# FFN Strassen-style block products: one PSUM tensor, adjacent Y/Z banks with a fused two-bank subtraction, norm sums served inside the FFN loop, and half of the q evacuation moved to VectorE

A Trainium2 kernel in raw Bass for eight cores, reviewed for correctness before it was run.

## The reference

~~~python
import jax, jax.numpy as jnp
from jax import lax
import numpy as np
D_MODEL = 1024
BATCH = 8
SEQ = 4096
DEPTH = 2
CHUNK = 64
GLA_HEADS = 4
KEY_WIDTH = D_MODEL // 2
VAL_WIDTH = D_MODEL
HEAD_K = KEY_WIDTH // GLA_HEADS
HEAD_V = VAL_WIDTH // GLA_HEADS
GATE_RANK = 16
GATE_TAU = 16.0
CONV_CH = D_MODEL
CONV_WIDTH = 3
FFN_HIDDEN = -(-8 * D_MODEL // (3 * 256)) * 256
IN_WIDTH = 2 * KEY_WIDTH + 2 * VAL_WIDTH + GATE_RANK + 3 * CONV_CH + 2 * D_MODEL
NORM_EPS = 1e-6
kernel_name = "gla_shortconv_gated_hybrid"
def _split_points():
    sizes = (KEY_WIDTH, KEY_WIDTH, VAL_WIDTH, VAL_WIDTH, GATE_RANK,
             CONV_CH, CONV_CH, CONV_CH, D_MODEL, D_MODEL)
    return tuple(int(v) for v in np.cumsum(sizes)[:-1])
def rmsnorm(x, g):
    xf = x.astype(jnp.float32)
    y = xf * lax.rsqrt(jnp.mean(xf * xf, axis=-1, keepdims=True) + NORM_EPS)
    return (y * g.astype(jnp.float32)).astype(x.dtype)
def gla_chunk_causal(q, k, v, log_a):
    b_sz, s_len = q.shape[0], q.shape[1]
    n_chunks = s_len // CHUNK
    def to_chunks(t):
        return t.astype(jnp.float32).reshape(b_sz, n_chunks, CHUNK, GLA_HEADS, t.shape[-1]).transpose(1, 0, 3, 2, 4)
    qc, kc, vc, lc = to_chunks(q), to_chunks(k), to_chunks(v), to_chunks(log_a)
    cum = jnp.cumsum(lc, axis=3)
    cum_end = cum[:, :, :, -1:, :]
    kd = kc * jnp.exp(cum_end - cum)
    gamma = jnp.exp(cum_end[:, :, :, 0, :])
    def step(state, inp):
        q_i, kd_i, v_i, g_i = inp
        state = g_i[..., None] * state + jnp.einsum('bhlk,bhlv->bhkv', kd_i, v_i)
        o_i = jnp.einsum('bhlk,bhkv->bhlv', q_i, state)
        return state, o_i
    s0 = jnp.zeros((b_sz, GLA_HEADS, HEAD_K, HEAD_V), jnp.float32)
    _, o = lax.scan(step, s0, (qc, kd, vc, gamma))
    return o.transpose(1, 0, 3, 2, 4).reshape(b_sz, s_len, GLA_HEADS, HEAD_V)
def causal_depthwise_conv(u, w, bias):
    rhs = w.astype(u.dtype)[:, None, :]
    y = lax.conv_general_dilated(u, rhs, window_strides=(1,), padding=[(CONV_WIDTH - 1, 0)],
                                 dimension_numbers=('NWC', 'WIO', 'NWC'),
                                 feature_group_count=u.shape[-1])
    return y + bias.astype(u.dtype)
def setup_inputs(seed: int = 0) -> dict:
    key = jax.random.key(seed)
    ks = jax.random.split(key, 20)
    def nrm(k, shape, scale):
        return jax.random.normal(k, shape, jnp.float32) * scale
    def gain(k, shape):
        return 1.0 + 0.02 * jax.random.normal(k, shape, jnp.float32)
    return {
        "x": nrm(ks[0], (BATCH, SEQ, D_MODEL), 1.0),
        "norm1_g": gain(ks[1], (DEPTH, D_MODEL)),
        "w_in": nrm(ks[2], (DEPTH, D_MODEL, IN_WIDTH), D_MODEL ** -0.5),
        "w_fg2": nrm(ks[3], (DEPTH, GATE_RANK, KEY_WIDTH), GATE_RANK ** -0.5),
        "b_fg": nrm(ks[4], (DEPTH, KEY_WIDTH), 0.01),
        "gla_norm_g": gain(ks[5], (DEPTH, HEAD_V)),
        "w_oa": nrm(ks[6], (DEPTH, VAL_WIDTH, D_MODEL), VAL_WIDTH ** -0.5),
        "conv_w": nrm(ks[7], (DEPTH, CONV_WIDTH, CONV_CH), CONV_WIDTH ** -0.5),
        "conv_b": nrm(ks[8], (DEPTH, CONV_CH), 0.01),
        "w_ob": nrm(ks[9], (DEPTH, CONV_CH, D_MODEL), CONV_CH ** -0.5),
        "w_o": nrm(ks[10], (DEPTH, D_MODEL, D_MODEL), D_MODEL ** -0.5),
        "norm2_g": gain(ks[11], (DEPTH, D_MODEL)),
        "w_ffn_gate": nrm(ks[12], (DEPTH, D_MODEL, FFN_HIDDEN), D_MODEL ** -0.5),
        "w_ffn_up": nrm(ks[13], (DEPTH, D_MODEL, FFN_HIDDEN), D_MODEL ** -0.5),
        "w_ffn_down": nrm(ks[14], (DEPTH, FFN_HIDDEN, D_MODEL), FFN_HIDDEN ** -0.5),
        "final_g": gain(ks[15], (D_MODEL,)),
    }
def reference(x, norm1_g, w_in, w_fg2, b_fg, gla_norm_g, w_oa, conv_w, conv_b, w_ob, w_o,
              norm2_g, w_ffn_gate, w_ffn_up, w_ffn_down, final_g):
    b_sz, s_len, _ = x.shape
    split_pts = _split_points()
    for l in range(DEPTH):
        h = rmsnorm(x, norm1_g[l])
        proj = jnp.einsum('bsd,de->bse', h, w_in[l])
        q, k, v, r, fz, gb_in, gc_in, cx, ga, gb = jnp.split(proj, split_pts, axis=-1)
        fg = jnp.einsum('bsr,rk->bsk', fz, w_fg2[l]) + b_fg[l]
        log_a = jax.nn.log_sigmoid(fg.astype(jnp.float32)) / GATE_TAU
        qh = q.reshape(b_sz, s_len, GLA_HEADS, HEAD_K) * (HEAD_K ** -0.5)
        kh = k.reshape(b_sz, s_len, GLA_HEADS, HEAD_K)
        vh = v.reshape(b_sz, s_len, GLA_HEADS, HEAD_V)
        ah = log_a.reshape(b_sz, s_len, GLA_HEADS, HEAD_K)
        o = gla_chunk_causal(qh, kh, vh, ah)
        o = o * lax.rsqrt(jnp.mean(o * o, axis=-1, keepdims=True) + NORM_EPS) * gla_norm_g[l].astype(jnp.float32)
        o = o.reshape(b_sz, s_len, VAL_WIDTH).astype(x.dtype) * jax.nn.silu(r)
        y_a = jnp.einsum('bsv,vd->bsd', o, w_oa[l])
        conv = causal_depthwise_conv(gc_in * cx, conv_w[l], conv_b[l])
        y_b = jnp.einsum('bsc,cd->bsd', gb_in * conv, w_ob[l])
        mix = jax.nn.sigmoid(ga) * y_a + jax.nn.sigmoid(gb) * y_b
        x = x + jnp.einsum('bsd,de->bse', mix, w_o[l])
        h2 = rmsnorm(x, norm2_g[l])
        hid = jax.nn.silu(jnp.einsum('bsd,df->bsf', h2, w_ffn_gate[l])) * jnp.einsum('bsd,df->bsf', h2, w_ffn_up[l])
        x = x + jnp.einsum('bsf,fd->bsd', hid, w_ffn_down[l])
    return rmsnorm(x, final_g)
~~~

## The kernel before

This version passed the check below.

Parts that the change does not touch are left out, as marked.

~~~python
import itertools
import numpy as np
import concourse.bass as bass
import concourse.mybir as mybir
from concourse.bass_utils import run_bass_kernel_spmd
from contextlib import ExitStack
F32 = mybir.dt.float32
BF16 = mybir.dt.bfloat16
AF = mybir.ActivationFunctionType
ALU = mybir.AluOpType
D = 1024
KC = 8
T = 512
NTS = 4
DEPTH = 2
FF = 2816
NFC = 22
EPS = 1e-6
NW = {"mix": 4, "ffn": 5}
WSLOT = {"mix": 5120, "ffn": 3584}
NPAIR = 11
GQ = 22
PIECE = 256
NPIECE = 66
# ... lines 25 to 29 left out
class Trk:
    def __init__(self, nc, es):
# ... lines 32 to 36 left out
        for n, h in (("pe", nc.tensor), ("act", nc.scalar), ("dve", nc.vector),
                     ("pool", nc.gpsimd), ("sp", nc.sync)):
            self.E[n] = _Eng(n, h, es.enter_context(nc.semaphore("s_" + n)))
    def newsem(self, name):
        return [self.es.enter_context(self.nc.semaphore(name)), 0]
# ... lines 42 to 77 left out
    def op(self, en, R, W, f):
# ... lines 79 to 82 left out
        self.record(R, W, (e.sem, e.cnt, en))
    def mms(self, W, mms):
        e = self.E["pe"]
        ev = (e.sem, e.cnt + 1, "pe")
# ... lines 87 to 122 left out
PROD = ["M3", "M4", "M5", "M2", "M1", "M7", "M6"]
WSUM = {"M7": 0, "M6": 1, "M2": 2, "M1": 3, "M5": 4, "M4": 5, "M3": 6}
HSUM = {"M5": 0, "M2": 1, "M1": 2, "M3": 3, "M4": 4, "M6": 5, "M7": 6}
PH = [("mix", 0), ("ffn", 0), ("mix", 1), ("ffn", 1)]
BLOCKS = {"mix": _mixer_blocks(), "ffn": _ffn_blocks()}
MIXSIZE = [128 * b[1] * b[2] for b in BLOCKS["mix"]]
def build_nc(S):
    NT = S // T
    nc = bass.Bass("TRN2", target_bir_lowering=False)
    din = lambda n, s: nc.dram_tensor(n, s, F32, kind="ExternalInput").ap()
# ... lines 133 to 138 left out
    y_d = nc.dram_tensor("y", [NT, 128, KC * T], F32, kind="ExternalOutput").ap()
    xs_d = nc.dram_tensor("xs", [NT, 128, KC * T], F32).ap()
    scr = {}
    for l in range(DEPTH):
        for bi, b in enumerate(BLOCKS["mix"]):
            scr[("mix", l, bi)] = nc.dram_tensor("sc_mix%d_%s" % (l, b[0]), [128, b[1] * b[2]], BF16).ap()
        for q in range(GQ):
            scr[("gu", l, q)] = nc.dram_tensor("sc_gu%d_%d" % (l, q), [128, 28 * 128], BF16).ap()
        scr[("dn", l)] = nc.dram_tensor("sc_dn%d" % l, [128, 7, 44 * 128], BF16).ap()
    h2_d = nc.dram_tensor("h2", [DEPTH, NT, 128, KC * T], BF16).ap()
# ... lines 149 to 151 left out
    with ExitStack() as es:
        tk = Trk(nc, es)
        op, mms, dma = tk.op, tk.mms, tk.dma
        sb = lambda n, s, d: es.enter_context(nc.sbuf_tensor("sb_" + n, s, d))
# ... lines 156 to 173 left out
        AW = 26656
# ... lines 175 to 177 left out
        span = {}
        def carve(shape, dt, mode, keys, split=False):
            n = int(np.prod(shape))
            w = n if dt == F32 else n // 2
# ... lines 182 to 191 left out
        R1 = lambda n, a: [(n, i) for i in range(a)]
        qT = carve([4, T], BF16, "mix", R1("qT", 4), True)
        fza = carve([T], F32, "mix", ["fza"])
        eb = [carve([T], F32, "mix", ["eb%d" % i]) for i in range(2)]
        kd = carve([NTS, 512], BF16, "mix", R1("kd", NTS), True)
        grs = carve([NTS, 1024], BF16, "mix", R2("grs", NTS, 2), True)
        ogtok = [carve([512], BF16, "mix", [("og", i, j) for j in range(2)], True) for i in range(2)]
        spb = carve([4, T + 4], F32, "mix", R1("spb", 4), True)
        v_s = carve([NTS, 1024], BF16, "mix", R2("v", NTS, 2), True)
        S32 = [carve([4, 256], F32, "mix", [("S32", i, j) for j in range(4)], True) for i in range(2)]
        S16 = [carve([2, 256], BF16, "mix", [("S16", i)]) for i in range(4)]
        at_og = ao[0]
        ogT = carve([KC, T], BF16, "mix", [("ogT", i, j, k) for i in range(NTS) for j in range(2) for k in range(2)])
        junk = carve([256], BF16, "mix", ["junk"])
        pin = carve([4, PIECE], F32, "mix", ["pin"])
        pout = carve([7, PIECE], BF16, "mix", R1("pout", 7), True)
        ub = [carve([T + 2], F32, "mix", [("ub", i)]) for i in range(2)]
        for i in range(2):
            m_, a_, b_ = span[("ub", i)]
            span[("ubh", i)], span[("ub", i)] = (m_, a_, a_ + 2), (m_, a_ + 2, b_)
        tmp = [carve([T], F32, "mix", [("tmp", i)]) for i in range(4)]
        at_gbc = ao[0]
        gbcT = carve([KC, T], BF16, "mix", R1("gbcT", KC), True)
        tga = carve([KC, T], BF16, "mix", R1("ga", KC), True)
        tgb = carve([KC, T], BF16, "mix", R1("gb", KC), True)
        ao[0] = at_og
        dec = carve([4, T], F32, "mix", R1("dec", 4), True)
        ao[0] = at_gbc
        kdT = carve([4, T], BF16, "mix", R1("kdT", 4), True)
        mixT = v_s.rearrange("p a b -> p (a b)").rearrange("p (a b) -> p a b", a=KC)
        ao[0] = 0
        hs = [carve([4, T], BF16, "ffn", [("hs", m)]) for m in range(5)]
        c21 = carve([T], F32, "ffn", ["c21"])
        bt = [carve([2, T], BF16, "ffn", [("bt", i, j) for j in range(2)], True) for i in range(2)]
        ho = [carve([7, T], BF16, "ffn", [("ho", c, i) for i in range(7)], True) for c in range(NPAIR)]
        ao[0] = 0
        xT.append(carve([KC, T], F32, "fx", [("xT", 2, kc) for kc in range(KC)], True))
        ao[0] = span[("ho", 9, 0)][1]
        h27 = carve([KC, T], BF16, "fh", [("h27", kc) for kc in range(KC)], True)
        ring = wring[:, :].bitcast(F32)
        at_s3 = NW["ffn"] * WSLOT["ffn"] // 2
        s3, c12 = (ring[:, at_s3 + i * T:at_s3 + (i + 1) * T] for i in range(2))
        gt = [hT[i // 2][:, 4 - 4 * (i // 2) + 2 * (i % 2):6 - 4 * (i // 2) + 2 * (i % 2), :].rearrange("p a b -> p (a b)").bitcast(F32)
              for i in range(4)]
        for k, (m, a, b) in span.items():
            tk.alias[k] = [k2 for k2, (m2, a2, b2) in span.items() if (m2 != m or k2[0] != k[0]) and a < b2 and a2 < b]
        other = {}
        for i in range(4):
            for kc in range(2):
                other[("hT", i // 2, 4 - 4 * (i // 2) + 2 * (i % 2) + kc)] = [("gt", i)]
            other[("gt", i)] = [("hT", i // 2, 4 - 4 * (i // 2) + 2 * (i % 2) + kc) for kc in range(2)]
        slot = {(k, i): (i * WSLOT[k], (i + 1) * WSLOT[k]) for k in NW for i in range(NW[k])}
        slot["s3"], slot["c12"] = ((2 * at_s3 + 2 * i * T, 2 * at_s3 + 2 * (i + 1) * T) for i in range(2))
        meets = {a: [b for b in slot if b[0] != a[0] and slot[a][0] < slot[b][1] and slot[b][0] < slot[a][1]] for a in slot}
        named = lambda a: a if a in ("s3", "c12") else ("ws",) + a
        other.update({named(a): [named(b) for b in meets[a]] for a in slot})
        tk.alias.update(other)
        pb = [es.enter_context(nc.psum_tensor("pb%d" % i, [128, 512], F32)) for i in range(8)]
        BK = lambda i: ("bank", i)
        ring, ri = [list(range(8))], [0]
        def set_ring(l):
            ring[0], ri[0] = l, 0
        def bank():
            b = ring[0][ri[0] % len(ring[0])]
            ri[0] += 1
            return b
        pkc = lambda c: pk[:, c:c + 1]
        steps = [(p, t) for p in range(4) for t in range(NT if PH[p][0] == "mix" else NT // 2)]
        seq, tail = [], []
        for s, (p, t) in enumerate(steps):
# ... lines 262 to 271 left out
        wst = {"next": 0, "free": {k: [(k, i) for i in range(NW[k])] for k in NW}, "live": set(), "loaded": {}, "cur": 0, "kind": "mix"}
        wsem = {a: tk.newsem("ws_%s%d" % a) for a in slot if isinstance(a, tuple)}
        stsem = [tk.newsem("st%d" % i) for i in range(NW["mix"])]
        fsem = [tk.newsem("fs%d" % i) for i in range(NW["mix"])]
        def issue_loads(most=99):
            while wst["next"] < len(seq) and most > 0:
                most -= 1
                j = wst["next"]
                s, bi = seq[j]
                k, l = PH[steps[s][0]]
                ok = [a for a in wst["free"][k] if not any(b in wst["live"] for b in meets[a])
                      and not (a == ("mix", 3) and wst["kind"] == "ffn")]
                if not ok:
                    break
                a = ok[0]
# ... lines 287 to 326 left out
        NPS = 6
# ... lines 328 to 342 left out
        def prep_jobs(l):
# ... lines 344 to 370 left out
            for i in range(NPIECE):
# ... lines 372 to 374 left out
                for _ in range(5):
                    yield lambda: None
        def mm(out, lhsT, rhs, first, last):
            return lambda pe: pe.matmul(out, lhsT, rhs, start=first, stop=last)
        def fm_group(b, w, wk, col0, rhsT, rkeys, m=128, nk=KC):
            mms([BK(b)], [(mm(pb[b][0:m, :], w[:, kc, col0:col0 + m], rhsT[:, kc, :], kc == 0, kc == nk - 1),
                           [wk] + rkeys(kc)) for kc in range(nk)])
        def fm_groups_kco(specs, rhsT, rkeys):
            e = tk.E["pe"]
            for kc in range(KC):
                for (b, w, wk, col0) in specs:
                    R = [wk] + rkeys(kc)
# ... lines 387 to 394 left out
        def tm_group(b, w, wk, ts, lhsT, lkeys):
            mms([BK(b)], [(mm(pb[b][:, :], lhsT[:, kc, ts * 128:(ts + 1) * 128], w[:, kc, :], kc == 0, kc == KC - 1),
                           [wk] + lkeys(kc)) for kc in range(KC)])
        xsem = [[tk.newsem("xl%d_%d" % (i, j)) for j in range(4)] for i in range(3)]
        osem = [[tk.newsem("xo%d_%d" % (i, j)) for j in range(2)] for i in range(2)]
        dc_of = [0, 0]
        ysem = [[tk.newsem("yo%d_%d" % (i, j)) for j in range(4)] for i in range(2)]
        def load_x(xb, t, first=False, q="sp", js=range(4)):
            src = x_d if first else xs_d
            for j in js:
                dma(q, [] if first else [("xs", t, j // 2)], [("xT", xb, 2 * j), ("xT", xb, 2 * j + 1)], xsem[xb][j],
                    lambda qq, j=j: qq.dma_start(out=xT[xb][:, 2 * j:2 * j + 2, :],
                                                 in_=src[t][:, 2 * j * T:(2 * j + 2) * T].rearrange("p (a b) -> p a b", a=2)))
        def store_x(xb, t, j, dst, key):
            dma("sp", [("xT", xb, 4 * j + i) for i in range(4)], [(key, t, j)], osem[xb][j],
                lambda q: q.dma_start(out=dst[t][:, 4 * j * T:(4 * j + 4) * T].rearrange("p (a b) -> p a b", a=4),
                                      in_=xT[xb][:, 4 * j:4 * j + 4, :]))
        def norm(xb, out_op, rest=4, gap=0):
            for j in range(4):
                i = min(j, 1)
                op("act", [("xT", xb, 2 * j), ("xT", xb, 2 * j + 1)], [("sq", i)],
                   lambda h, j=j, i=i: h.activation(out=sq[i][:], in_=xT[xb][:, 2 * j:2 * j + 2, :], func=AF.Square))
                yield
                if j:
                    op("dve", [("sq", 0), ("sq", 1)], [("sq", 0)],
                       lambda h: h.tensor_tensor(out=sq[0][:], in0=sq[0][:], in1=sq[1][:], op=ALU.add))
                yield
                for _ in range(gap):
                    yield
            op("dve", [("sq", 0)], [("sq", 0)],
               lambda h: h.tensor_tensor(out=sq[0][:, 0, :], in0=sq[0][:, 0, :], in1=sq[0][:, 1, :], op=ALU.add))
            for _ in range(rest):
                yield
            b = bank()
            mms([BK(b)], [(mm(pb[b][:, :], ones32[:, :], sq[0][:, 0, :], True, True), ["ones32", ("sq", 0)])])
            rstd_of(b)
            yield
            for kc in range(KC):
                out_op(kc)
                if gap or kc % 2:
                    yield
                for _ in range(gap):
                    yield
        def rstd_of(b, to=None, key="rstd"):
            to = rstd[:] if to is None else to
            op("act", [BK(b), "epsb"], [key, BK(b)],
               lambda h: h.activation(out=to, in_=pb[b][:, :], func=AF.Ln, bias=epsb[:, 0:1]))
            op("act", [key], [key], lambda h: h.activation(out=to, in_=to, func=AF.Exp, scale=-0.5))
        def norm_first():
            b, b2 = bank(), bank()
            def busy(n):
                mms([BK(b2)], [(mm(pb[b2][:, 0:128], ones32[:, :], ones32[:, :], True, True), ["ones32"]) for _ in range(n)])
            busy(40)
            for j in range(4):
                i = j % 2
                op("act", [("xT", 0, 2 * j)], [("sqh", i, 0)],
                   lambda h, j=j, i=i: h.activation(out=sq[i][:, 0, :], in_=xT[0][:, 2 * j, :], func=AF.Square))
                op("dve", [("xT", 0, 2 * j + 1)], [("sqh", i, 1)],
                   lambda h, j=j, i=i: h.tensor_tensor(out=sq[i][:, 1, :], in0=xT[0][:, 2 * j + 1, :], in1=xT[0][:, 2 * j + 1, :], op=ALU.mult))
                for c in range(2):
                    mms([BK(b)] if j + c == 0 else [], [(mm(pb[b][:, :], ones32[:, :], sq[i][:, c, :], j + c == 0, j + c == 4), ["ones32", ("sqh", i, c)])])
                if j < 3:
                    busy(6)
            tk.record([], [BK(b)], (tk.E["pe"].sem, tk.E["pe"].cnt, "pe"))
            rstd_of(b)
            busy(12)
            for kc in range(KC):
                op("dve", [("xT", 0, kc), "rstd", "pk"], [("hT", 0, kc)],
                   lambda h, kc=kc: h.scalar_tensor_tensor(out=hT[0][:, kc, :], in0=xT[0][:, kc, :], scalar=pkc(kc),
                                                           in1=rstd[:], op0=ALU.mult, op1=ALU.mult))
            for i in range(2):
                tk.reg[("sq", i)] = [None, {}]
                for c in range(2):
                    ev = tk.reg[("sqh", i, c)]
                    for e_ in [ev[0]] + list(ev[1].values()):
                        tk.record([("sq", i)], [], e_)
        def norm_h(xb, g0, dst, keys, rest=4, gap=0):
            def out_op(kc):
                op("dve", [("xT", xb, kc), "rstd", "pk"], [keys[kc]],
                   lambda h, kc=kc: h.scalar_tensor_tensor(out=dst[:, kc, :], in0=xT[xb][:, kc, :], scalar=pkc(g0 + kc),
                                                           in1=rstd[:], op0=ALU.mult, op1=ALU.mult))
            return norm(xb, out_op, rest, gap)
        def square_y(hf, dc):
            at = 1 if dc_of[hf] else 0
            dc_of[hf] += 1
            op("act", [("xT", hf, dc)], [("sq", hf)],
               lambda h: h.activation(out=sq[hf][:, at, :], in_=xT[hf][:, dc, :], func=AF.Square))
            if at:
                op("dve", [("sq", hf)], [("sq", hf)],
                   lambda h: h.tensor_tensor(out=sq[hf][:, 0, :], in0=sq[hf][:, 0, :], in1=sq[hf][:, 1, :], op=ALU.add))
        def sum_y(hf, to=None, key="rstd"):
            assert dc_of[hf] == KC
            dc_of[hf] = 0
            b = bank()
            mms([BK(b)], [(mm(pb[b][:, :], ones32[:, :], sq[hf][:, 0, :], True, True), ["ones32", ("sq", hf)])])
            rstd_of(b, to, key)
        def out_y(hf, t, kc, r, key, wide=4):
            op("dve", [("xT", hf, kc), key, "pk"], [("xT", hf, kc)],
               lambda h: h.scalar_tensor_tensor(out=xT[hf][:, kc, :], in0=xT[hf][:, kc, :], scalar=pkc(100 + kc),
                                                in1=r, op0=ALU.mult, op1=ALU.mult))
            if kc % wide == wide - 1:
                a = kc + 1 - wide
                dma("sp", [("xT", hf, a + i) for i in range(wide)], [("y", t, a)], osem[hf][a // 4] if wide == 4 else ysem[hf][a // 2],
                    lambda q: q.dma_start(out=y_d[t][:, a * T:(a + wide) * T].rearrange("p (a b) -> p a b", a=wide),
                                          in_=xT[hf][:, a:a + wide, :]))
        def residual(s, b, dc):
            xb = steps[s][1] % 2
            op("dve", [BK(b), ("xT", xb, dc)], [("xT", xb, dc), BK(b)],
               lambda h, b=b, dc=dc: h.tensor_tensor(out=xT[xb][:, dc, :], in0=pb[b][:, :], in1=xT[xb][:, dc, :], op=ALU.add))
            if dc % 4 == 3:
                store_x(xb, steps[s][1], dc // 4, xs_d, "xs")
        def interleave(ga, gb, nbp):
            it, a_done, b_done = 0, False, False
            while not (a_done and b_done):
                if not a_done:
                    a_done = next(ga, "end") == "end"
                for _ in range(nbp[it % len(nbp)]):
                    if not b_done:
                        b_done = next(gb, "end") == "end"
                it += 1
                yield
        def mixer(s):
# ... lines 517 to 527 left out
            def gate1():
# ... lines 529 to 532 left out
                for hh in range(4):
                    ei = hh % 2
                    op("act", [BK(bs[hh]), "nbfg"], ["eb%d" % ei, BK(bs[hh])],
                       lambda h, hh=hh, ei=ei: h.activation(out=eb[ei], in_=pb[bs[hh]][:, :], func=AF.Exp, scale=-1.0,
                                                            bias=nbfg[:, l * 4 + hh:l * 4 + hh + 1]))
                    op("act", ["eb%d" % ei], [("spb", hh)],
                       lambda h, hh=hh, ei=ei: h.activation(out=spb[:, hh, 0:T], in_=eb[ei], func=AF.Ln, bias=1.0))
            def gate2(hh):
                op("dve", [("spb", hh), "cst"], [("dec", hh)],
                   lambda h: h.tensor_tensor_scan(out=dec[:, hh, ::-1], data0=spb[:, hh, T:0:-1], data1=msk[:, ::-1], initial=0.0,
                                                  op0=ALU.add, op1=ALU.mult))
                op("dve", [("dec", hh), ("spb", hh)], [("gam", hh)],
                   lambda h: h.tensor_tensor(out=gam[:, hh, :], in0=dec[:, hh, ::64], in1=spb[:, hh, 0:T:64], op=ALU.add))
                op("act", [("dec", hh)], [("dec", hh)],
                   lambda h: h.activation(out=dec[:, hh, :], in_=dec[:, hh, :], func=AF.Exp, scale=-1.0 / 16.0))
                if hh == 3:
                    op("act", [("gam", i) for i in range(4)], [("gam", i) for i in range(4)],
                       lambda h: h.activation(out=gam[:], in_=gam[:], func=AF.Exp, scale=-1.0 / 16.0))
            def kdec(tp):
                b = bank()
                b16 = pb[b][:, :].bitcast(BF16)
                mms([BK(b)], [(lambda pe, i=i, hh=hh: pe.transpose(b16[:, i * 512 + hh * 128:i * 512 + (hh + 1) * 128],
                                                                   kdT[:, hh, (2 * tp + i) * 128:(2 * tp + i + 1) * 128], ident16[:]),
                               ["ident16", ("kdT", hh)]) for i in range(2) for hh in range(4)])
                op("act", [BK(b)], [("kd", 2 * tp), ("kd", 2 * tp + 1), BK(b)],
                   lambda h: h.activation(out=kd[:, 2 * tp:2 * tp + 2, :], in_=b16.rearrange("p (a b) -> p a b", a=2), func=AF.Copy))
            sl, wk, w = get_block("fzq")
            bs = [bank() for _ in range(5)]
            if s == 0:
                fm_groups_kco([(bs[i], w, wk, i * 128) for i in range(5)], h_, hk)
            else:
                fm_group(bs[0], w, wk, 0, h_, hk)
            op("dve", [BK(bs[0])], ["fza", BK(bs[0])], lambda h: h.tensor_copy(out=fza, in_=pb[bs[0]][:, :]))
            yield
            for hh in range(4):
                if hh == 2:
                    gate1()
                b = bs[1 + hh]
                if s:
                    fm_group(b, w, wk, 128 + hh * 128, h_, hk)
                op("act", [BK(b)], [("qT", hh), BK(b)],
                   lambda h, hh=hh, b=b: h.activation(out=qT[:, hh, :], in_=pb[b][:, :], func=AF.Copy, scale=128.0 ** -0.5))
                yield
            done_block(sl)
            def v_half(hf, after):
                sl, wk, w = get_block("v%d" % hf)
                for ts in range(NTS):
                    b = bank()
                    tm_group(b, w, wk, ts, h_, hk)
                    if (ts + hf) % 2:
                        op("act", [BK(b)], [("v", ts, hf), BK(b)],
                           lambda h, b=b, ts=ts: h.activation(out=v_s[:, ts, hf * 512:(hf + 1) * 512], in_=pb[b][:, :], func=AF.Copy))
                    else:
                        op("dve", [BK(b)], [("v", ts, hf), BK(b)],
# ... lines 587 to 592 left out
            for hh in range(4):
                b = bank()
                fm_group(b, w, wk, hh * 128, h_, hk)
                op("dve", [BK(b), ("dec", hh)], [("kdT", hh), BK(b)],
                   lambda h, b=b, hh=hh: h.tensor_tensor(out=kdT[:, hh, :], in0=pb[b][:, :], in1=dec[:, hh, :], op=ALU.mult))
                yield
            done_block(sl)
            def gen_r():
                ei = 0
                for hf in range(2):
                    sl, wk, w = get_block("r%d" % hf)
                    for ts in range(NTS):
                        b = bank()
                        tm_group(b, w, wk, ts, h_, hk)
                        ei = 1 - ei
                        op("act", [BK(b)], ["eb%d" % ei], lambda h, b=b, ei=ei: h.activation(out=eb[ei], in_=pb[b][:, :], func=AF.Sigmoid))
                        op("dve", [BK(b), "eb%d" % ei], [("grs", ts, hf), BK(b)],
                           lambda h, b=b, ts=ts, hf=hf, ei=ei: h.tensor_tensor(out=grs[:, ts, hf * 512:(hf + 1) * 512], in0=pb[b][:, :], in1=eb[ei], op=ALU.mult))
# ... lines 611 to 769 left out
        h2sem = [[tk.newsem("h2%s%d" % (n, i)) for i in range(2)] for n in ("l", "s")]
        def norm_h2(l, t, dst, keys, rest=4, gap=0):
            yield from norm_h(t % 2, gain2(l), dst, keys, rest, gap)
            dma("sp", keys, [("h2", l, t)], h2sem[1][t % 2],
# ... lines 774 to 777 left out
        def sums_h2():
            B = lambda r, c: hT[c - 1][:, 4 * (r - 1):4 * r, :]
            K = lambda r, c: [("hT", c - 1, 4 * (r - 1) + i) for i in range(4)]
# ... lines 781 to 786 left out
        def some_squares(n):
            for _ in range(n):
                if squares:
                    square_y(*squares.pop(0))
        def some_late():
            while late:
                late.pop(0)()
                yield
        def ffn(s):
            p, j = steps[s]
            l = PH[p][1]
            last = j == NT // 2 - 1
            if not late:
                set_ring(list(range(8)))
            read_to_end[0] = -1
# ... lines 802 to 810 left out
            def prod(wk, lhsT, rhs, nm, b, onto, lo, hi, n):
                fs = []
                for k in range(lo, hi):
                    r, rk = rhs(nm, k)
                    fs.append((lambda pe, r=r, k=k: pe.matmul(pb[b][:, :], lhsT(k), r, start=(k == 0 and not onto), stop=(k == n - 1),
                                                              skip_group_check=onto), [wk, rk]))
                mms([BK(b)] if lo == 0 else [], fs)
                if lo:
                    tk.record([], [BK(b)], (tk.E["pe"].sem, tk.E["pe"].cnt, "pe"))
            def add(bo, b, sk, s_, alu):
                op("dve", [sk], [BK(bo)] if bo == b else [BK(bo), BK(b)],
                   lambda h: h.tensor_tensor(out=pb[bo][:, :], in0=pb[b][:, :], in1=s_, op=alu))
            def keep(b, k, t_, func=AF.Copy):
                op("act", [], [BK(b), k], lambda h: h.activation(out=t_, in_=pb[b][:, :], func=func))
            def gate(i, b):
                keep(b, ("gt", i), gt[i], AF.Silu)
            def swiglu(pr, i, b):
                out, k = ((bt[pr % 2][:, i, :], ("bt", pr % 2, i)) if i < 2 else (ho[pr][:, 3 - i, :], ("ho", pr, 3 - i)))
                op("dve", [("gt", i)], [BK(b), k], lambda h: h.tensor_tensor(out=out, in0=pb[b][:, :], in1=gt[i], op=ALU.mult))
            def sums_ho(c):
                S, X = ho[c], bt[c % 2]
                xk = [("bt", c % 2, i) for i in range(2)]
                hk = lambda *at: [("ho", c, i) for i in at]
                op("dve", xk + hk(0, 1), hk(3, 4), lambda h: h.tensor_tensor(out=S[:, 3:5, :], in0=X, in1=S[:, 0:2, :], op=ALU.subtract))
                op("dve", hk(0, 1), hk(2), lambda h: h.tensor_tensor(out=S[:, 2, :], in0=S[:, 1, :], in1=S[:, 0, :], op=ALU.add))
                op("dve", xk + hk(0, 1), hk(5, 6), lambda h: h.tensor_tensor(out=S[:, 5:7, :], in0=X, in1=S[:, 1::-1, :], op=ALU.add))
            def onto_x(b, hf, dc):
                op("dve", [], [BK(b), ("xT", hf, dc)],
                   lambda h: h.tensor_tensor(out=xT[hf][:, dc, :], in0=xT[hf][:, dc, :], in1=pb[b][:, :], op=ALU.add))
                if l == DEPTH - 1:
                    squares.append((hf, dc))
            for q in range(GQ):
                pr, up = q // 2, q % 2
                sl, wk, w3 = get_block("%s%d" % ("gu"[up], pr))
                w = w3.rearrange("p o (h a b) -> p (o h) a b", h=2, a=7)
                four = lambda nm, b, onto, w=w, wk=wk: prod(
                    wk, lambda k: w[:, k // 2, WSUM[nm], (k % 2) * 128:(k % 2 + 1) * 128], rhs_h2, nm, b, onto, 0, 4, 4)
                W, V, Z, Y = (bank() for _ in range(4))
                out = (lambda i, b, pr=pr: swiglu(pr, i, b)) if up else gate
                four("M3", W, False)
                keep(W, "s3", s3)
                yield
                four("M4", V, False)
                add(Z, V, "s3", s3, ALU.add)
                yield
                yield from some_late()
                some_squares(2)
                four("M5", W, True)
                keep(W, "c12", c12)
                out(0, W)
                yield
                four("M2", V, True)
                keep(V, "c21", c21)
                out(1, V)
                yield
                four("M1", Z, True)
                add(Y, Z, "c12", c12, ALU.subtract)
                add(Z, Z, "c21", c21, ALU.subtract)
                yield
                def last7(four=four, out=out, Y=Y):
                    four("M7", Y, True)
                    out(2, Y)
                def last6(four=four, out=out, Z=Z, sl=sl):
                    four("M6", Z, True)
                    out(3, Z)
                    done_block(sl)
                late.extend([last7, last6])
                if up:
                    late.append(lambda pr=pr: sums_ho(pr))
            for n in range(4):
                W, V, Z, Y = (bank() for _ in range(4))
                held = {}
                def part(nm, b, onto, lo=0, hi=NPAIR, n=n, held=held):
                    if lo == 0:
                        held[nm] = get_block("d%d%s" % (n, nm))
                    sl, wk, w = held[nm]
                    prod(wk, lambda k: w[:, 0, k * 128:(k + 1) * 128], rhs_ho, nm, b, onto, lo, hi, NPAIR)
                    if hi == NPAIR:
                        done_block(sl)
                if n == 0:
                    e_ = NPAIR - 1
                    part("M3", W, False, 0, 8)
                    yield from some_late()
# ... lines 894 to 897 left out
                    part("M3", W, False, e_, NPAIR)
                    keep(W, "s3", s3)
                    part("M4", V, False, 5, NPAIR)
                    add(Z, V, "s3", s3, ALU.add)
                    yield
                else:
                    part("M3", W, False)
                    keep(W, "s3", s3)
                    yield
                    part("M4", V, False)
                    add(Z, V, "s3", s3, ALU.add)
                    yield
                    yield from some_late()
                some_squares(2)
                part("M5", W, True)
                keep(W, "c12", c12)
                yield
                part("M2", V, True)
                keep(V, "c21", c21)
                some_squares(2)
                yield
                part("M1", Z, True)
                add(Y, Z, "c12", c12, ALU.subtract)
                add(Z, Z, "c21", c21, ALU.subtract)
                onto_x(W, 1, 2 * n)
                onto_x(V, 0, 2 * n + 1)
                yield
                def last7(part=part, Y=Y, n=n):
                    part("M7", Y, True)
                    onto_x(Y, 0, 2 * n)
                def last6(part=part, Z=Z, n=n):
                    part("M6", Z, True)
                    onto_x(Z, 1, 2 * n + 1)
                    if n % 2 and l < DEPTH - 1:
                        for hf in range(2):
                            store_x(hf, 2 * j + hf, n // 2, xs_d, "xs")
                late.extend([last7, last6])
            if s == len(steps) - 1:
                op("act", ["epsb"], [("ss", 0, 0)], lambda h: h.activation(out=ss[0][:, 0:1], in_=epsb[:, 0:1], func=AF.Ln))
            if last:
                yield from some_late()
        load_x(0, 0, True, "act")
        issue_loads(1)
        epsb = sb("epsb", [128, 1], F32)
        mhalf = sb("mhalf", [128, 4], F32)
        op("dve", [], ["ones32"], lambda h: h.memset(ones32[:], 1.0 / D))
        op("dve", [], ["epsb"], lambda h: h.memset(epsb[:], EPS))
        op("dve", [], ["mhalf"], lambda h: h.memset(mhalf[:], -0.5))
        for n, t, src in (("pk", pk[:], pk_d), ("wfg", wfg[:], wfg_d), ("cst", cst[:], cst_d)):
            dma("act", [], [n], tk.newsem("c_" + n), lambda q, t=t, src=src: q.dma_start(out=t, in_=src))
        for q in xsem[0]:
            tk.wait(tk.E["pool"], q[0], q[1])
# ... lines 950 to 962 left out
        NG = NT // 2
# ... lines 964 to 980 left out
        def sides(s):
# ... lines 982 to 985 left out
            if k == "mix":
# ... lines 987 to 990 left out
                if t < NT - 1:
                    yield from do(load_x, n, t + 1, p == 0)
                    yield from lead(16)
                    yield from norm_h(n, l * 8, hT[n], hk(n))
                    if t == 0 and l:
                        yield from slowly(0, 0, 2)
                else:
                    yield from do(load_h2, l, 0)
                    yield from until_read(s)
                    yield from do(load_h2, l, 1)
                    yield from lead(6)
                    yield from sums_h2()
            else:
                yield from lead(16)
                if t == 0:
                    yield from slowly(0, 0, 7)
                    yield from norm_h2(l, NT - 1, h27, [("h27", kc) for kc in range(KC)], 8, 4)
                    yield from slowly(1, 1, 7)
                else:
                    for hf in range(2):
                        if l == DEPTH - 1:
                            sum_y(hf)
                            yield
                            for kc in range(KC):
                                out_y(hf, 2 * (t - 1) + hf, kc, rstd[:], "rstd")
                                yield from lead(4)
                    for hf in range(2):
                        yield from slowly(hf, 2 * t + hf, 7 if l == DEPTH - 1 else 9)
                yield from until_read(s)
                if t < NG - 1:
                    for hf in range(2):
                        yield from do(load_h2, l, 2 * (t + 1) + hf)
                    yield from lead(4)
                    yield from sums_h2()
                elif l < DEPTH - 1:
# ... lines 1026 to 1028 left out
        GROUPS = {"mix": 87, "ffn": 180}
        RUN = {"mix": mixer, "ffn": ffn}
        for s, (p, t) in enumerate(steps):
# ... lines 1032 to 1035 left out
            todo = jobs.get(s, [])
            n, gi = len(todo), 0
            for _ in RUN[kind](s):
                gi += 1
                next(sg, None)
                while todo and gi * (n + 1) > GROUPS[kind] * (n - len(todo) + 1):
                    todo.pop(0)()
            for _ in sg:
                pass
            while todo:
                todo.pop(0)()
        some_squares(len(squares))
        sum_y(0)
        sum_y(1, c21, "c21")
        for hf in range(2):
            for kc in range(KC):
                out_y(hf, NT - 2 + hf, kc, c21 if hf else rstd[:], "c21" if hf else "rstd", 2)
        e = tk.E["sp"]
        for o in osem + ysem + xsem:
            for q in o:
                tk.wait(e, q[0], q[1])
    return nc
def _host_inputs(inp):
    f = lambda a: np.asarray(a, np.float32)
    pk = np.zeros((128, 116), np.float32)
    fm = lambda v: f(v).reshape(-1, 128).T
# ... lines 1062 to 1105 left out
_NC_CACHE = {}
def kernel(**inp):
    x = np.asarray(inp["x"], np.float32)
    B, S, _ = x.shape
    NT = S // T
# ... lines 1111 to 1119 left out
~~~

## The change

The change makes one VectorE instruction do the two subtractions that follow M1, writing `Z - c12` to bank Y and `Z - c21` to bank Z. For this the eight PSUM banks become one tensor, Y and Z become neighbouring banks, and `c12` and `c21` lie side by side in the weight ring while `s3` takes the old place of `c21`. To keep the bank ring in step with groups of four, the sum of the gapped norm and those that `sum_y` took inside the FFN steps are requested through `ask` and computed in the finished V bank of the previous group. Two of the four q copies in the mixer also move from ScalarE to VectorE.

~~~diff
--- before.py
+++ after.py
@@ -220,18 +220,19 @@
         kdT = carve([4, T], BF16, "mix", R1("kdT", 4), True)
         mixT = v_s.rearrange("p a b -> p (a b)").rearrange("p (a b) -> p a b", a=KC)
         ao[0] = 0
         hs = [carve([4, T], BF16, "ffn", [("hs", m)]) for m in range(5)]
-        c21 = carve([T], F32, "ffn", ["c21"])
+        s3 = carve([T], F32, "ffn", ["s3"])
         bt = [carve([2, T], BF16, "ffn", [("bt", i, j) for j in range(2)], True) for i in range(2)]
         ho = [carve([7, T], BF16, "ffn", [("ho", c, i) for i in range(7)], True) for c in range(NPAIR)]
         ao[0] = 0
         xT.append(carve([KC, T], F32, "fx", [("xT", 2, kc) for kc in range(KC)], True))
         ao[0] = span[("ho", 9, 0)][1]
         h27 = carve([KC, T], BF16, "fh", [("h27", kc) for kc in range(KC)], True)
         ring = wring[:, :].bitcast(F32)
         at_s3 = NW["ffn"] * WSLOT["ffn"] // 2
-        s3, c12 = (ring[:, at_s3 + i * T:at_s3 + (i + 1) * T] for i in range(2))
+        both = ring[:, at_s3:at_s3 + 2 * T].rearrange("p (a b) -> p a b", a=2)
+        c12, c21 = both[:, 0, :], both[:, 1, :]
         gt = [hT[i // 2][:, 4 - 4 * (i // 2) + 2 * (i % 2):6 - 4 * (i // 2) + 2 * (i % 2), :].rearrange("p a b -> p (a b)").bitcast(F32)
               for i in range(4)]
         for k, (m, a, b) in span.items():
             tk.alias[k] = [k2 for k2, (m2, a2, b2) in span.items() if (m2 != m or k2[0] != k[0]) and a < b2 and a2 < b]
@@ -240,14 +241,15 @@
             for kc in range(2):
                 other[("hT", i // 2, 4 - 4 * (i // 2) + 2 * (i % 2) + kc)] = [("gt", i)]
             other[("gt", i)] = [("hT", i // 2, 4 - 4 * (i // 2) + 2 * (i % 2) + kc) for kc in range(2)]
         slot = {(k, i): (i * WSLOT[k], (i + 1) * WSLOT[k]) for k in NW for i in range(NW[k])}
-        slot["s3"], slot["c12"] = ((2 * at_s3 + 2 * i * T, 2 * at_s3 + 2 * (i + 1) * T) for i in range(2))
+        slot["c12"], slot["c21"] = ((2 * at_s3 + 2 * i * T, 2 * at_s3 + 2 * (i + 1) * T) for i in range(2))
         meets = {a: [b for b in slot if b[0] != a[0] and slot[a][0] < slot[b][1] and slot[b][0] < slot[a][1]] for a in slot}
-        named = lambda a: a if a in ("s3", "c12") else ("ws",) + a
+        named = lambda a: a if a in ("c12", "c21") else ("ws",) + a
         other.update({named(a): [named(b) for b in meets[a]] for a in slot})
         tk.alias.update(other)
-        pb = [es.enter_context(nc.psum_tensor("pb%d" % i, [128, 512], F32)) for i in range(8)]
+        pbs = es.enter_context(nc.psum_tensor("pb", [128, 8, 512], F32))
+        pb = [pbs[:, i, :] for i in range(8)]
         BK = lambda i: ("bank", i)
         ring, ri = [list(range(8))], [0]
         def set_ring(l):
             ring[0], ri[0] = l, 0
@@ -424,12 +426,15 @@
             op("dve", [("sq", 0)], [("sq", 0)],
                lambda h: h.tensor_tensor(out=sq[0][:, 0, :], in0=sq[0][:, 0, :], in1=sq[0][:, 1, :], op=ALU.add))
             for _ in range(rest):
                 yield
-            b = bank()
-            mms([BK(b)], [(mm(pb[b][:, :], ones32[:, :], sq[0][:, 0, :], True, True), ["ones32", ("sq", 0)])])
-            rstd_of(b)
-            yield
+            if gap:
+                yield from ask(0)
+            else:
+                b = bank()
+                sum_sq(0, b)
+                rstd_of(b)
+                yield
             for kc in range(KC):
                 out_op(kc)
                 if gap or kc % 2:
                     yield
@@ -481,14 +486,20 @@
                lambda h: h.activation(out=sq[hf][:, at, :], in_=xT[hf][:, dc, :], func=AF.Square))
             if at:
                 op("dve", [("sq", hf)], [("sq", hf)],
                    lambda h: h.tensor_tensor(out=sq[hf][:, 0, :], in0=sq[hf][:, 0, :], in1=sq[hf][:, 1, :], op=ALU.add))
-        def sum_y(hf, to=None, key="rstd"):
+        def sum_y(hf, b, to=None, key="rstd"):
             assert dc_of[hf] == KC
             dc_of[hf] = 0
-            b = bank()
-            mms([BK(b)], [(mm(pb[b][:, :], ones32[:, :], sq[hf][:, 0, :], True, True), ["ones32", ("sq", hf)])])
+            sum_sq(hf, b)
             rstd_of(b, to, key)
+        def sum_sq(i, b):
+            mms([BK(b)], [(mm(pb[b][:, :], ones32[:, :], sq[i][:, 0, :], True, True), ["ones32", ("sq", i)])])
+        asked = []
+        def ask(i):
+            asked.append(i)
+            while asked:
+                yield
         def out_y(hf, t, kc, r, key, wide=4):
             op("dve", [("xT", hf, kc), key, "pk"], [("xT", hf, kc)],
                lambda h: h.scalar_tensor_tensor(out=xT[hf][:, kc, :], in0=xT[hf][:, kc, :], scalar=pkc(100 + kc),
                                                 in1=r, op0=ALU.mult, op1=ALU.mult))
@@ -569,10 +580,14 @@
                     gate1()
                 b = bs[1 + hh]
                 if s:
                     fm_group(b, w, wk, 128 + hh * 128, h_, hk)
-                op("act", [BK(b)], [("qT", hh), BK(b)],
-                   lambda h, hh=hh, b=b: h.activation(out=qT[:, hh, :], in_=pb[b][:, :], func=AF.Copy, scale=128.0 ** -0.5))
+                if hh < 2:
+                    op("act", [BK(b)], [("qT", hh), BK(b)],
+                       lambda h, hh=hh, b=b: h.activation(out=qT[:, hh, :], in_=pb[b][:, :], func=AF.Copy, scale=128.0 ** -0.5))
+                else:
+                    op("dve", [BK(b)], [("qT", hh), BK(b)],
+                       lambda h, hh=hh, b=b: h.tensor_scalar(out=qT[:, hh, :], in0=pb[b][:, :], scalar1=128.0 ** -0.5, scalar2=None, op0=ALU.mult))
                 yield
             done_block(sl)
             def v_half(hf, after):
                 sl, wk, w = get_block("v%d" % hf)
@@ -819,8 +834,12 @@
                     tk.record([], [BK(b)], (tk.E["pe"].sem, tk.E["pe"].cnt, "pe"))
             def add(bo, b, sk, s_, alu):
                 op("dve", [sk], [BK(bo)] if bo == b else [BK(bo), BK(b)],
                    lambda h: h.tensor_tensor(out=pb[bo][:, :], in0=pb[b][:, :], in1=s_, op=alu))
+            def less_both(y, z):
+                assert z == y + 1
+                op("dve", ["c12", "c21"], [BK(y), BK(z)],
+                   lambda h: h.tensor_tensor(out=pbs[:, y:y + 2, :], in0=pbs[:, z:z + 1, :].broadcast_to([128, 2, T]), in1=both, op=ALU.subtract))
             def keep(b, k, t_, func=AF.Copy):
                 op("act", [], [BK(b), k], lambda h: h.activation(out=t_, in_=pb[b][:, :], func=func))
             def gate(i, b):
                 keep(b, ("gt", i), gt[i], AF.Silu)
@@ -838,18 +857,26 @@
                 op("dve", [], [BK(b), ("xT", hf, dc)],
                    lambda h: h.tensor_tensor(out=xT[hf][:, dc, :], in0=xT[hf][:, dc, :], in1=pb[b][:, :], op=ALU.add))
                 if l == DEPTH - 1:
                     squares.append((hf, dc))
+            of_last = None
             for q in range(GQ):
                 pr, up = q // 2, q % 2
                 sl, wk, w3 = get_block("%s%d" % ("gu"[up], pr))
                 w = w3.rearrange("p o (h a b) -> p (o h) a b", h=2, a=7)
                 four = lambda nm, b, onto, w=w, wk=wk: prod(
                     wk, lambda k: w[:, k // 2, WSUM[nm], (k % 2) * 128:(k % 2 + 1) * 128], rhs_h2, nm, b, onto, 0, 4, 4)
-                W, V, Z, Y = (bank() for _ in range(4))
+                W, V, Y, Z = (bank() for _ in range(4))
+                left, of_last = of_last, V
                 out = (lambda i, b, pr=pr: swiglu(pr, i, b)) if up else gate
+                now = asked and left is not None and not up
+                if now:
+                    sum_sq(asked[0], left)
                 four("M3", W, False)
                 keep(W, "s3", s3)
+                if now:
+                    rstd_of(left)
+                    asked.pop(0)
                 yield
                 four("M4", V, False)
                 add(Z, V, "s3", s3, ALU.add)
                 yield
@@ -863,10 +890,9 @@
                 keep(V, "c21", c21)
                 out(1, V)
                 yield
                 four("M1", Z, True)
-                add(Y, Z, "c12", c12, ALU.subtract)
-                add(Z, Z, "c21", c21, ALU.subtract)
+                less_both(Y, Z)
                 yield
                 def last7(four=four, out=out, Y=Y):
                     four("M7", Y, True)
                     out(2, Y)
@@ -877,9 +903,9 @@
                 late.extend([last7, last6])
                 if up:
                     late.append(lambda pr=pr: sums_ho(pr))
             for n in range(4):
-                W, V, Z, Y = (bank() for _ in range(4))
+                W, V, Y, Z = (bank() for _ in range(4))
                 held = {}
                 def part(nm, b, onto, lo=0, hi=NPAIR, n=n, held=held):
                     if lo == 0:
                         held[nm] = get_block("d%d%s" % (n, nm))
@@ -916,10 +942,9 @@
                 keep(V, "c21", c21)
                 some_squares(2)
                 yield
                 part("M1", Z, True)
-                add(Y, Z, "c12", c12, ALU.subtract)
-                add(Z, Z, "c21", c21, ALU.subtract)
+                less_both(Y, Z)
                 onto_x(W, 1, 2 * n)
                 onto_x(V, 0, 2 * n + 1)
                 yield
                 def last7(part=part, Y=Y, n=n):
@@ -1008,10 +1033,11 @@
                     yield from slowly(1, 1, 7)
                 else:
                     for hf in range(2):
                         if l == DEPTH - 1:
-                            sum_y(hf)
-                            yield
+                            assert dc_of[hf] == KC
+                            dc_of[hf] = 0
+                            yield from ask(hf)
                             for kc in range(KC):
                                 out_y(hf, 2 * (t - 1) + hf, kc, rstd[:], "rstd")
                                 yield from lead(4)
                     for hf in range(2):
@@ -1044,10 +1070,10 @@
                 pass
             while todo:
                 todo.pop(0)()
         some_squares(len(squares))
-        sum_y(0)
-        sum_y(1, c21, "c21")
+        sum_y(0, bank())
+        sum_y(1, bank(), c21, "c21")
         for hf in range(2):
             for kc in range(KC):
                 out_y(hf, NT - 2 + hf, kc, c21 if hf else rstd[:], "c21" if hf else "rstd", 2)
         e = tk.E["sp"]
~~~

## The check

The check is the build for the chip, then a run in the instruction-level simulator with its race detector on. The run must end, and the outputs must be finite and agree with the reference within bounds. The ways it can end:

A. it passes
B. a data race: two accesses to the same memory (SBUF, PSUM or DRAM) that nothing orders, a PSUM bank conflict among them
C. a semaphore race: a wait that different increments can meet, or an increment or clear that is not ordered with a wait and can change what the wait sees
D. deadlock or hang: instructions wait on each other for ever, whether the build finds the cycle, the simulator stops, or the run times out
E. NaN or inf turns up in an output or on the way
F. wrong values: finite, but they differ from the reference by more than the check allows
G. a read of memory that was never written or still holds another tile's data, or an access out of bounds
H. the build refuses the kernel: no space, an operand or instruction that the hardware rules do not allow, or a check of the builder such as low-precision accumulation
I. the chip stops the program with an error

## The review, before the run

**Fused subtraction.** `less_both` reads Z twice through a step-0 dimension and writes `pbs[:, y:y+2, :]`.
- Row 0 is Y = Z - c12 and row 1 is Z = Z - c21, matching the order of `both`.
- The first 512 writes go only to Y. The next 512 write each Z element at the step that reads it, so an ascending stream is safe.
- fp32 `tensor_tensor` has no two-port mode (Trainium skill, "VectorE: DVE Perf Modes"), so the halves are not processed out of order.
- Only one input is in PSUM.
- The op declares `["c12", "c21"]` read and both banks written. M1 before it and M7/M6 after it are therefore ordered.

**Adjacency.** `assert z == y + 1` holds if the ring advances only in fours inside `ffn`.
- 22 gate/up groups plus 4 down groups take 104 banks, which is 13 × 8. A step that starts with `late` non-empty, and so skips `set_ring`, still begins at bank 0.
- Y/Z are always {2,3} or {6,7}.
- The visible callers inside `ffn` (`sum_y` and the h27 norm with gap 4) now use `ask`.
- The least trusted place is the omitted branch `elif l < DEPTH - 1`. It probably normalises tile 0 from `xT[2]` during the down phase.
  - With gap 0 it would call `bank()`. If that came before the n=3 allocation, the group would be 5,6,7,0 and the assert would stop the build.
  - With a nonzero gap there, `ask` would never be served.

**Written bits.** Matmuls onto Y and Z use `start=False` over VectorE data, so the bits must already be set (Trainium skill, "PSUM — Partial Sum Buffer"). The first FFN groups use the same bank set {2,3},{6,7} as before, only permuted. Later starts hit only W and V banks, so the Y/Z bits persist.

**The `left` bank.** It is V of the previous, odd group. Its last uses are `keep(V, "c21", c21)` and `swiglu(1, V)`, both earlier in program order and tracked by `BK`. The current group uses the other four banks, and V is rewritten only in the next group, after `rstd_of(left)`. `now` cannot change between its two tests, since no yield separates them.

**Service time of `ask`.** A group that starts with `late` non-empty yields 7 or 8 times.
- For the last layer with t ≥ 1, the first request comes near yield 17 and is served at q=4. The second comes near 62 and is served at q=10.
- Output then ends near 106, and the x loads are issued by about 163 at worst. `onto_x` for xT[1] chunk 0 needs its data near 170, and that piece is loaded by about 139.
- For h27, the request near 80 is served at q=12 and the writes finish near 128. `ho[9]` is first written near 149, so h27 does not overwrite it.
- `dc_of` is reset at the request. New squares start only in the down phase, so `sq` is not disturbed first.

**Moved buffers.** `c12` and `c21` occupy ring elements 17920–19968, inside mix slot 3 (15360–20480) and above the ffn slots. `slot`, `meets` and `named` were updated together. `s3` sits at arena words 5120–5632, over `grs` for ts=3. `span` generates that alias, and neither `xT[2]` nor h27 reaches it. The final `sum_y(1, bank(), c21, "c21")` writes ring memory when no mix load remains.

**PSUM as one tensor.** It is 8 × 2 KiB, exactly the space. Slices remain within one bank for every visible matmul. The SBUF arenas already rely on address-level tracking, so sharing a tensor should create no false race.

**q copies.** `tensor_scalar` with one multiply gives the same scaled bf16 result. The bank and `("qT", hh)` keys are unchanged.

**Synchronisation.** No new semaphore or DMA is added. Waits still follow program order.

Chances: A 77%, B 3%, C 1%, D 3%, E 1%, F 4%, G 1%, H 9%, I 1%.

Forecast: A

## The result

The version passed the check. It also gave the right result on a Trainium2 chip.

## Why

The version passed the check and was right on the chip. No run with a part of the change left out is shown. What follows is therefore an argument from the code, and every slip named is not run.

**The fused subtraction.** One instruction reads bank Z twice, through `pbs[:, z:z+1, :].broadcast_to([128, 2, T])`, and writes `pbs[:, y:y+2, :]`.
- The first 512 elements go to Y and leave Z intact. The next 512 replace each Z element after its last use.
- This depends on Y coming before Z, which the new order `W, V, Y, Z = (bank() for _ in range(4))` gives.
- With the old order Z, Y, and the destination and `both` reordered to suit, the first pass of an ascending stream would have overwritten Z. By that order Y would then be Z - c21 - c12, which is not the value wanted.
- `both` must hold c12 first. Swapping the names in `c12, c21 = both[:, 0, :], both[:, 1, :]` alone would give each bank the other's subtrahend, since `keep` writes the two by name while `less_both` reads `both` by row.

**Adjacent banks.** `assert z == y + 1` fails at build time if the ring slips to the group 5, 6, 7, 0. That is the one start of the eight at which Y and Z are not neighbours, so a slip by two or three banks would pass it.
- 22 groups plus 4 make 26 × 4 = 104 = 13 × 8 banks, so a step that skips `set_ring` still starts at bank 0.
- The old `sum_y` and the gapped norm each took one bank in the middle of a step. `ask` and `left` exist to stop that.
- Since the build finished, the assert held for every group, including beside the left-out lines under `elif l < DEPTH - 1`.

**The borrowed bank.** At an even group, `left` is V of the odd group before it.
- Its last readers, `keep(V, "c21", c21)` and `out(1, V)`, both list the bank key as written. `sum_sq(asked[0], left)` is therefore ordered after them.
- The group between uses the other four banks. The next `four("M4", V, False)` on that bank comes after `rstd_of(left)` in code order and takes the same key.
- Borrowing Y or Z instead would have met the pending `last7` and `last6`.

**Service of requests.** `ask` waits with `while asked: yield`.
- If no later even group remained, the drain `for _ in sg: pass` would never end, and the build itself would hang.
- The count for the last layer puts the two services at q=4 and q=10, well before q=20. The finished build shows that every request was met.

**Written bits.** The matmuls onto Y and Z use `start=False` over data that VectorE wrote, so the bits must be set beforehand.
- The first groups need them in banks {2,3} and {6,7}, the same sets as in the version that passed before.
- In the visible lines of the FFN, `start=True` falls only on W and V banks. `sum_sq` covers all 512 columns of a V bank, so it leaves no column with a clear bit.

**Moved buffers.** `c12` and `c21` together fill exactly the ring range that `s3` and `c12` filled, and `slot` and `named` changed with them. `s3` takes the arena place of the old `c21`, whose aliases `span` computes. Leaving `"s3"` in `named` would have broken the name lookup for the new slot `c21`, a string to which `("ws",) + a` cannot be applied.

**Not settled.** Whether and where the left-out branch draws a bank or makes a request, and with what margin, cannot be read from the visible lines.

## On a chip

A simulator pass leaves open how PSUM's written bits stand when the kernel starts, and how the silicon treats an output overlapping its own re-read input. The Trainium skill, "PSUM — Partial Sum Buffer", says the bits persist from earlier kernels and behave per quadrant and column. For the overlap nothing shown gives a rule for this exact form, but the reported chip run was right.

## The review in hindsight

The forecast was right. Two steps decided it. One was the element order in "Row 0 is Y = Z - c12 and row 1 is Z = Z - c21", with Z's in-place write falling in the second pass. The other was the bank tally, "22 gate/up groups plus 4 down groups take 104 banks, which is 13 × 8".

It named the left-out `elif l < DEPTH - 1` branch as the least trusted place, for a stray `bank()` or an unserved `ask`. The finished build shows that no `ask` went unserved and that no group began at bank 5; it does not show that the branch draws no bank.

One sentence is worded too flatly. "Y/Z are always {2,3} or {6,7}" is stated flatly, yet it holds only if that branch draws no bank at a harmful moment, as the next lines of the review themselves say. Also, "a step that starts with `late` non-empty" was covered for the ring index. The review did not spell out that the old `late` jobs use banks 6 and 7, while the first new group takes 0 to 3. That check also comes out clean.

## What to carry to other kernels

When two operations are fused into one that re-reads its own output, write out the element order and check that the in-place part comes in the last pass that reads it, and that the instruction has no two-port mode that would split that order. When banks must be neighbours, count every allocation through a whole step, side work included, and keep an assert at the point of use; an assert on adjacency alone does not check which banks are taken. When side work waits for a service point in the main loop, count that such a point still follows the latest request, because otherwise the drain loop never ends.
